# A change to a kernel

A Trainium2 kernel in Tile. Each change is traced through the code before it is run; then its result is given, and at the end why.

## The inputs

From the reference program:

~~~python
D_MODEL = 1024
BATCH = 1
SEQ = 1024
DEPTH = 2
DEC_BATCH = 8
DEC_SEQ = 1
PAST_LEN = 1024
PAGE_SIZE = 128
HEAD_DIM = 64
ROT_DIM = HEAD_DIM // 4
ROPE_THETA = 500000.0
Q_BLOCK = 128
EPS = 1e-6
FOX_HEADS = 8
FOX_WIDTH = FOX_HEADS * HEAD_DIM
RNN_WIDTH = D_MODEL // 2
RNN_BLOCKS = 8
RNN_BLOCK_W = RNN_WIDTH // RNN_BLOCKS
CONV_W = 4
LRU_C = 8.0
DSA_HEADS = D_MODEL // HEAD_DIM
DSA_KV_HEADS = 4
DSA_GROUP = DSA_HEADS // DSA_KV_HEADS
IDX_HEADS = 8
IDX_DIM = 64
TOPK_MAX = 256
D_FF = 4 * D_MODEL
N_FOX_LAYERS = (DEPTH + 1) // 2
N_DSA_LAYERS = DEPTH // 2
AB_SIZES = (FOX_WIDTH, FOX_WIDTH, FOX_WIDTH, FOX_HEADS, RNN_WIDTH, RNN_WIDTH)
C_SIZES = (DSA_HEADS * HEAD_DIM, DSA_KV_HEADS * HEAD_DIM, DSA_KV_HEADS * HEAD_DIM, IDX_HEADS * IDX_DIM, IDX_DIM, IDX_HEADS)
kernel_name = 'hybrid_fox_rglru_dsa_step'
~~~

The reference program's inputs, by name, type and shape:

~~~text
x_prompt: float32 [1, 1024, 1024]
x_sample: float32 [8, 1, 1024]
cache_fox_kv: float32 [1, 80, 128, 2, 8, 64]
cache_fox_logf: float32 [1, 80, 128, 8]
state_lru_conv: float32 [1, 8, 3, 512]
state_lru_h: float32 [1, 8, 512]
cache_dsa_kv: float32 [1, 80, 128, 2, 4, 64]
cache_dsa_idx_k: float32 [1, 80, 128, 64]
page_table: int32 [8, 8]
norm_mix: float32 [2, 1024]
norm_ffn: float32 [2, 1024]
norm_final: float32 [1024]
ab_w_in: float32 [1, 1024, 2568]
ab_b_f: float32 [1, 8]
ab_conv_w: float32 [1, 4, 512]
ab_conv_b: float32 [1, 512]
ab_gate_a_w: float32 [1, 8, 64, 64]
ab_gate_a_b: float32 [1, 512]
ab_gate_x_w: float32 [1, 8, 64, 64]
ab_gate_x_b: float32 [1, 512]
ab_lambda: float32 [1, 512]
ab_w_out: float32 [1, 1024, 1024]
c_w_in: float32 [1, 1024, 2120]
c_idx_norm_g: float32 [1, 64]
c_idx_norm_b: float32 [1, 64]
c_w_out: float32 [1, 1024, 1024]
ffn_w1: float32 [2, 1024, 4096]
ffn_w2: float32 [2, 4096, 1024]
~~~

## The kernel

This version passes the check below. Parts that the changes do not touch are left out, as marked.

~~~python
from contextlib import ExitStack
import numpy as np
import concourse.bass as bass
import concourse.tile as tile
from concourse import mybir
F32 = mybir.dt.float32
F32R = mybir.dt.float32r
BF = mybir.dt.bfloat16
I32 = mybir.dt.int32
AF = mybir.ActivationFunctionType
ALU = mybir.AluOpType
AX = mybir.AxisListType
PSUM = bass.MemoryType.PSUM
DRAM = bass.MemoryType.DRAM
SP = mybir.EngineType.SP
D = 1024
S = 1024
NB = 8
T = S + NB
# ... lines 20 to 24 left out
def _consts():
# ... lines 26 to 35 left out
    C = np.ones((128, T), f)
    Sn = np.zeros((128, T), f)
    for h in (0, 64):
        C[h:h + 8] = cos.T
        C[h + 8:h + 16] = cos.T
        Sn[h:h + 8] = -sin.T
        Sn[h + 8:h + 16] = sin.T
    c["rope_c"], c["rope_s"] = C, Sn
# ... lines 44 to 61 left out
    c["dig"] = (dig & 0xffffffff).astype(np.uint32).view(np.int32)
    return c
def _r(ap):
# ... lines 65 to 79 stand in the diff
        self.vt, self.seq, self.gen, self.waiting = vt, seq, gen, False
class Driver:
    def __init__(self):
        self.flags, self.live, self.now, self.n, self.blocked_on = set(), [], 0.0, 0, []
    def spawn(self, gen):
        self.live.append(Stream(self.now, self.n, gen))
        self.n += 1
# ... lines 87 to 91 left out
    def run(self):
        while self.live:
# ... lines 94 to 96 left out
            for e in self.live:
# ... lines 98 to 112 left out
                self.now = max(self.now, e.vt)
                e.vt += v
                ran = True
# ... lines 116 to 122 stand in the diff
        vp_ = ctx.enter_context(tc.tile_pool(name="v", bufs=NV))
        hp = ctx.enter_context(tc.tile_pool(name="h", bufs=NH))
        cp = ctx.enter_context(tc.tile_pool(name="cst", bufs=1))
        sp = ctx.enter_context(tc.tile_pool(name="sm", bufs=2))
        pb = ctx.enter_context(tc.tile_pool(name="pb", bufs=8, space=PSUM))
        dr = ctx.enter_context(tc.tile_pool(name="dr", bufs=1, space=DRAM))
        def carve(pool, size, tag, cap, shape, dt, name):
            b = 2 if dt == BF else 4
            tag, cap = TAGS.get((tag, name), (tag, cap))
# ... lines 132 to 138 stand in the diff
            return carve(up, UB, "u", NU, shape, dt, name)
        def V(shape, dt=F32, name="v"):
            return carve(vp_, UB // 2, "v", NV, shape, dt, name)
        def H(dt=F32, name="h"):
            return carve(hp, 4 * UB, "h", NH, [128, 4, T], dt, name)
        def bank(name="b"):
            tag, cap = PTAGS.get(name, PTAGS["b"])
            return pb.tile([128, 512], F32, tag=tag, name=name, bufs=cap)
        sml = cp.tile([128, SMALL[-1]], F32, name="small")
        tops, slots = dict(zip("g01", (0, SMALL[0], SMALL[0]))), {}
        def small(area, shape, name, bufs=1, dt=F32):
            n = int(np.prod(shape[1:]))
            if name not in slots:
                slots[name] = [tops[area], 0]
                tops[area] += n * bufs
                assert tops[area] <= (SMALL[0] if area == "g" else SMALL[1]), (area, tops)
            o = slots[name]
# ... lines 156 to 162 stand in the diff
            return nc.scalar.activation(out=out, in_=in_, func=func, **kw)
        def tt(out, a, b, op):
            return nc.vector.tensor_tensor(out=out, in0=a, in1=b, op=op)
        def gt(out, a, b, op):
            return nc.gpsimd.tensor_tensor(out=out, in0=a, in1=b, op=op)
        def ts(out, a, s1, s2=None, op0=ALU.mult, op1=None, **kw):
            if op1 is not None:
# ... lines 170 to 175 left out
        mm = nc.tensor.matmul
        dense = [None]
        def late(i):
            if dense[0] is not None:
                tc.add_manual_dep(i.ins, dense[0], LATER, reason="order")
            return i
        dma = nc.sync.dma_start
        ADD, SUB, MUL, MAX = ALU.add, ALU.subtract, ALU.mult, ALU.max
        def tr(out, in_):
            n = in_.partition_size()
            return nc.tensor.transpose(out, in_, ident[:n, :n])
        def cst(key):
            src = C[key]
            t = small("g", list(src.shape), "c_" + key)
            dma(out=t, in_=src)
            return t
        DR = Driver()
        flags, need, spawn = DR.flags, DR.need, DR.spawn
        def phase(n):
            return "" if n < 25 or 93 <= n < 110 else "f"
        class Weights:
# ... lines 197 to 200 left out
            def load(self, n):
                while self.nl < min(n, len(self.srcs)):
                    src = self.srcs[self.nl]
                    raw = U(list(src.shape), F32, "wraw" + phase(self.nl))
# ... lines 205 to 207 left out
            def split(self, n):
                while self.ns < min(n, len(self.srcs)):
                    self.load(self.ns + 1)
                    raw = self.raw.pop(self.ns)
                    ph = phase(self.ns)
                    hi, lo = U(list(raw.shape), F32R, "whi" + ph), U(list(raw.shape), F32R, "wlo" + ph)
# ... lines 214 to 217 left out
            def get(self):
                self.split(self.ng + 1)
                r = self.hl.pop(self.ng)
# ... lines 221 to 225 left out
        w_ab, w_ao = I["ab_w_in"][0], I["ab_w_out"][0]
        w_ci, w_co = I["c_w_in"][0], I["c_w_out"][0]
# ... lines 228 to 258 left out
        def mm3(ps, pairs, n):
            last = len(pairs) - 1
# ... lines 261 to 277 left out
        dma(out=g0b, in_=bcast(I["norm_mix"][0]))
        dma(out=ident, in_=C["ident"])
# ... lines 280 to 287 left out
        ones = small("g", [128, 128], "ones")
        nc.vector.memset(ones, 1.0)
        X = [None, None]
# ... lines 291 to 293 left out
        def gen_x():
            pend = None
            for i in range(10):
                if i < 9:
                    n = 128 if i < 8 else NB
                    x = xq.pop(0)
                    jk = U([128, D], F32, "xjk")
# ... lines 301 to 305 left out
                if pend is not None:
                    i0, n0, jk0 = pend
                    for a in range(2):
                        p = bank()
                        pv = p.rearrange("p (k t) -> p k t", k=4)
# ... lines 311 to 335 left out
        def nat_out(raw, dst, t, sdst, vs=None, flip=True, vn=None):
            nat = U([128, 8, 128], F32, "nat")
            for a in range(2):
                p = bank()
                pv = p.rearrange("p (i f) -> p i f", i=4)
# ... lines 341 to 405 left out
        class Unit:
# ... lines 407 to 410 left out
            def steps_a(self):
# ... lines 412 to 414 left out
                for t in self.tiles:
                    n = t["n"]
                    lh, ks, s = t["q"](), t["k"], t["s"]()
# ... lines 418 to 436 left out
            def steps_b(self):
                prev = None
                for g in self.groups:
# ... lines 440 to 449 left out
                    prev = (g, ph)
# ... lines 451 to 453 left out
        dma(out=dmaskf, in_=C["dmask"])
# ... lines 455 to 457 left out
        dma(out=bf, in_=I["ab_b_f"].rearrange("a h -> h a"))
# ... lines 459 to 473 left out
        def gen_logf():
# ... lines 475 to 477 left out
            pv = p[:, :72].rearrange("p (i h) -> p i h", h=8)
# ... lines 479 to 535 left out
        def gen_lru_setup():
# ... lines 537 to 552 left out
            pv = p.rearrange("p (c x) -> p c x", c=4)
# ... lines 554 to 583 left out
        def gen_lru():
            yield from need("lru_set")
            for c2 in range(2):
                cts = (2 * c2, 2 * c2 + 1)
                xc, R, IG = {}, {}, {}
# ... lines 589 to 675 left out
        def ev_k(t, c, c0, n, ps):
            if c == 0:
                if t < 3:
                    kt = H(F32R, "kv")
# ... lines 680 to 712 left out
        def fox_units():
# ... lines 714 to 724 left out
            def make(t, j, e):
# ... lines 726 to 757 left out
                def pv(g, ph):
# ... lines 759 to 766 left out
                    ov = pst["o", key][:, e * 256:(e + 1) * 256]
# ... lines 768 to 780 left out
                u = Unit([tile_(0), tile_(1)], groups, pv, start, fin if e else None)
                u.pre = None
                return u
            def merge(o0, o1, rT, t, q0, done):
# ... lines 785 to 787 left out
                md = V([128, 2, 256], F32R, "md")
# ... lines 789 to 810 left out
        def gen_attn(units):
            prev = None
            it = iter(units)
            done = False
            while not done or prev is not None:
                u = None
                while not done and u is None:
                    try:
                        x = next(it)
                    except StopIteration:
                        done = True
                        break
                    if isinstance(x, tuple):
                        if prev is not None and any(f not in flags for f in x[1]):
                            yield from one_round(None, prev)
                            prev = None
                        yield from need(*x[1])
                    else:
                        u = x
                if u is None and prev is None:
                    break
                yield from one_round(u, prev)
                prev = u
        def one_round(u, prev):
            ga, gb = (u.steps_a() if u else None), (prev.steps_b() if prev else None)
            ca, cb = (u.cost_a if u else 1.0), (prev.cost_b if prev else 1.0)
# ... lines 837 to 851 left out
                        gb = None
            if prev and prev.fin:
# ... lines 854 to 859 stand in the diff
            ld, v = nc.values_load_multi_w_load_instructions(
                ptab[0:1, j0:j0 + n], engines=[SP], min_val=0, max_val=NPH - 1,
                skip_runtime_bounds_check_because="page ids index the pool by contract")
            if paged[0] is not None:
                for i in ld:
                    tc.add_manual_dep(i.ins, paged[0], LATER, reason="registers")
            return v
        paged = [None]
        def pdma(**kw):
            paged[0] = dma(**kw).ins.name
# ... lines 870 to 875 left out
        def page_pairs(load, step, lag):
            q = [load(0), load(1)]
            last = None
            for n in range(32):
                x = q.pop(0)
# ... lines 881 to 883 left out
                if last is not None:
                    lag(*last)
                last = (n, x)
                yield 2400.0
# ... lines 888 to 900 stand in the diff
            late(mm(p1, lhsT=tri, rhs=lfv, start=True, stop=True))
            mm(p2, lhsT=ones, rhs=lfv, start=True, stop=True)
# ... lines 903 to 912 left out
            tt(lfx, LF[:8, 8].unsqueeze(1).to_broadcast([8, 8, 8]), bm8x64.rearrange("p (b h) -> p b h", h=8), MUL)
            yield 1000.0
            pmm = bank()
            for g in range(8):
                mm(pmm[:64, 0:1], lhsT=LFd[:, g].rearrange("p b h -> p (b h)"), rhs=ones[:, 0:1], start=(g == 0), stop=False)
            mm(pmm[:64, 0:1], lhsT=lfx.rearrange("p b h -> p (b h)"), rhs=ones[:8, 0:1], start=False, stop=True)
            act(cs[:, 0:1], pmm[:64, 0:1])
            yield from need("q0", "q1", "q2", "q3")
            p = bank()
            for t in range(4):
                tr(p[:8, t * 128:(t + 1) * 128], QD[:, t])
            qn = V([128, 512], F32, "qn")
# ... lines 925 to 930 stand in the diff
                b, g = n // 4, 2 * (n % 4)
                if g == 0:
                    sd["v", b] = pages(8 * b, 8)
# ... lines 934 to 938 left out
                kp = U([128, 2, 512], F32, "kp")
                for e in range(2):
                    pdma(out=kp[:, e], in_=fkv[bass.ds(sd["v", b][g + e], 1), :, 0].rearrange("a s x -> (a s) x"))
                return kp
            def step_k(n, kp):
                b = n // 4
                gt(kp, kp, sd["q", b // 2][:, b % 2].unsqueeze(1).to_broadcast([128, 2, 512]), MUL)
            def lag_k(n, kp):
                b, g = n // 4, 2 * (n % 4)
                nc.vector.tensor_reduce(out=SQ[:, g:g + 2, b], in_=kp.rearrange("p g (h d) -> p g h d", h=8),
                                        axis=AX.X, op=ADD)
# ... lines 950 to 952 left out
            P = U([128, S], F32, "Pd")
            for a in range(2):
                p = bank()
                for g in range(4):
                    late(tr(p[:64, g * 128:(g + 1) * 128], SB[:, 4 * a + g]))
                act(P[:64, a * 512:(a + 1) * 512], p[:64])
            yield 3000.0
            mp = small("0", [64, 8], "mp")
            nc.vector.tensor_reduce(out=mp[:, 0:1], in_=P[:64], axis=AX.X, op=MAX)
            ts(mp[:, 3:4], mp[:, 0:1], -1.0, None, MUL)
            act(P[:64], P[:64], AF.Exp, bias=mp[:, 3:4], accum_out=mp[:, 4:5])
            yield 2500.0
            PT = V([128, 8, 8, 8], F32, "PTd")
            p = bank()
            for g in range(8):
                tr(p[:, g * 64:(g + 1) * 64], P[:64, g * 128:(g + 1) * 128])
            act(PT, p.rearrange("p (g b h) -> p g b h", g=8, b=8))
            yield 1500.0
            def load_v(n):
                b, g = n // 4, 2 * (n % 4)
                if g == 0:
                    sd["v", b] = pages(8 * b, 8)
                vp = U([128, 2, 8, 64], F32, "vp")
                for e in range(2):
                    pdma(out=vp[:, e].rearrange("p h d -> p (h d)"),
                        in_=fkv[bass.ds(sd["v", b][g + e], 1), :, 1].rearrange("a s x -> (a s) x"))
                return vp
            def step_v(n, vp):
                b, g = n // 4, 2 * (n % 4)
                gt(vp, vp, PT[:, g:g + 2, b].unsqueeze(3).to_broadcast([128, 2, 8, 64]), MUL)
            def lag_v(n, vp):
                b, g = n // 4, 2 * (n % 4)
                vf = vp.rearrange("p e h d -> p e (h d)")
                if g == 0:
                    sd["acc"] = V([128, 512], F32, "accd")
# ... lines 988 to 991 left out
                if g == 6:
                    spawn(sum_v(b, sd["acc"]))
            def sum_v(b, acc):
                yield 2500.0
                pmm = bank()
                for t in range(4):
                    mm(pmm[:, t:t + 1], lhsT=acc[:, t * 128:(t + 1) * 128], rhs=ones[:, 0:1], start=True, stop=True)
                act(dec_o[:, :, b], pmm[:, 0:4])
# ... lines 1000 to 1002 left out
            hm = V([128, 4, 64], F32, "hm")
            dma(out=hm, in_=C["hm"])
            sel = V([128, 4, 128], F32, "sel")
# ... lines 1006 to 1013 left out
            pmm = bank()
# ... lines 1015 to 1033 left out
            pmm = bank()
# ... lines 1035 to 1047 left out
        def gen_xT():
# ... lines 1049 to 1051 left out
            for i in range(9):
# ... lines 1053 to 1056 left out
                for a in range(2):
                    p = bank()
                    pv = p.rearrange("p (k t) -> p k t", k=4)
# ... lines 1060 to 1077 left out
        class Norm:
# ... lines 1079 to 1105 left out
            def split(self, g, dh, dl, done):
                yield from self.rstd()
                c0, n = self.c0, self.n
                prev = None
                for m in range(5):
# ... lines 1111 to 1117 left out
                    prev = (l, t, h)
# ... lines 1119 to 1140 left out
        def ffn(ah, al, wait, after):
            hs = {}
# ... lines 1143 to 1185 left out
        QI1 = small("1", [128, 4, 8], "QI1")
        Q1 = small("1", [128, 8, 8], "Q1")
        K1 = small("1", [128, 2, 8], "K1")
        VN1 = small("1", [8, 256], "VN1")
        WI = small("1", [128, 9, 8], "WI")
        KIS = small("1", [64, 8], "KIS")
# ... lines 1192 to 1257 left out
        def post_kw(t, raw):
# ... lines 1259 to 1266 left out
            for a in range(3):
# ... lines 1268 to 1272 left out
                pv = p[:, :384].rearrange("p (i f) -> p i f", i=3)
# ... lines 1274 to 1326 left out
            act(KIS, p[:64, :8])
# ... lines 1328 to 1331 left out
        def gen_idx():
            yield from need("l1.ki")
            st["jk"] = U([128, 2, 1040], BF, "tjk")
            m0 = U([128, 2080], BF, "mask0")
            off = 0
            for i in range(4):
                masks[i] = m0[:, off:off + (i + 1) * 128]
                off += (i + 1) * 128
            dmk = V([128, 128], F32, "dmkt")
            dma(out=dmk, in_=C["dmask"])
            for i in range(2):
                if i:
                    nc.gpsimd.memset(masks[i][:, :i * 128], 0.0)
                nc.gpsimd.tensor_copy(out=masks[i][:, i * 128:(i + 1) * 128], in_=dmk)
                flags.add("l1.m%d" % i)
            for grp in ([2, 3], [4, 5], [6, 7]):
                if grp[0] >= 4:
                    mk = U([128, 2080], BF, "mask%d" % grp[0])
                    w0 = (grp[0] + 1) * 128
                    masks[grp[0]], masks[grp[1]] = mk[:, :w0], mk[:, w0:w0 + (grp[1] + 1) * 128]
                if grp[0] == 2:
                    s2 = U([128, 1040], F32, "sc")
                    sc[2], sc[3] = s2[:, :384], s2[:, 384:896]
                else:
                    for i in grp:
                        sc[i] = U([128, S], F32, "sc")[:, :(i + 1) * 128]
                if grp[0] == 2:
                    for t in range(4):
                        yield from need("l1.qi%d" % t)
                        for i in grp:
                            yield from idx_scores(i, 2 * t, 2)
                else:
                    for i in grp:
                        yield from idx_scores(i, 0, 8)
                for i in grp:
                    w = sc[i].shape[1]
                    nc.gpsimd.affine_select(out=sc[i][:, w - 128:w], in_=sc[i][:, w - 128:w], pattern=[[-1, 128]],
                                            compare_op=ALU.is_ge, fill=LOW, base=0, channel_multiplier=1)
                spawn(top_select(grp, [(sc[i], (i + 1) * 128, masks[i]) for i in grp]))
                flags.add("l1.sc%d" % grp[0])
            flags.add("hx_free")
        def idx_scores(i, h0, nh):
            n = (i + 1) * 128
            q = HX[0][:, 2 + i % 2, :S].rearrange("p (h s) -> p h s", h=8)
            nc.gpsimd.dma_start(out=q[:, h0:h0 + nh],
                                in_=d_qi[h0:h0 + nh, :, i * 128:(i + 1) * 128].rearrange("h r s -> r h s"))
            yield 3000.0
            s = sc[i]
            prev = None
            for h in range(h0, h0 + nh + 1):
                if h < h0 + nh:
                    r = U([128, S], F32, "rl")
                    for k0 in range(0, n, 512):
                        m = min(512, n - k0)
                        p = bank("s")
                        for x in range(2):
                            mm(p[:, :m], lhsT=q[:, h], rhs=kib[x][:, k0:k0 + m], start=(x == 0), stop=(x == 1))
                        act(r[:, k0:k0 + m], p[:, :m], AF.Relu)
                if prev is not None:
                    if h == 1:
                        ts(s[:, :n], prev[:, :n], WI[:, i, 0:1], None, MUL)
                    else:
                        stt(s[:, :n], prev[:, :n], WI[:, i, h - 1:h], s[:, :n], MUL, ADD)
                prev = r
                yield 2 * n / 2.4 + 50
        def top_select(grp, rows):
            na = NACT[grp[0]]
            A = slice(0, na)
            F, cd, d = [small("1", [128, 2], nm, bufs=3, dt=I32) for nm in ("tF", "tcd", "td")]
# ... lines 1401 to 1406 stand in the diff
                                        accum_out=cnt[:, j:j + 1])
            for j in range(2):
                nc.gpsimd.memset(thr[:, j:j + 1], 2 * TOPK - 0.5 - rows[j][1] if j < na else TOPK - 0.5)
            cost = CM[grp[0]] * (n1 / 0.96 + 600)
# ... lines 1411 to 1417 left out
            for b in range(30, -1, -1):
                ts(cd, F, 1 << b, None, ALU.bitwise_xor)
                for j in range(2):
                    if j < na:
                        act(jk[:, 0, :rows[j][1]], rows[j][0], AF.Sign, bias=cd[:, j:j + 1].bitcast(F32),
# ... lines 1423 to 1440 left out
                count(j, thr[:, j:j + 1], ALU.is_gt)
            ts(cnt, cnt, -1.0, float(TOPK), MUL, ADD)
# ... lines 1443 to 1450 stand in the diff
                stt(cu[:, :n], cu[:, :n], cnt[:, j:j + 1], eq[:, :n], ALU.is_le, MUL)
                stt(eq[:, :n], sj, th, cu[:, :n], ALU.is_gt, ADD)
                ts(m[:, :n], eq[:, :n], -1.0, -NEG, ADD, MUL)
                sc.pop(grp[j])
                flags.add("l1.m%d" % grp[j])
                yield 5 * n / 0.96
        def dsa_units():
# ... lines 1458 to 1463 left out
            def make(i, g):
# ... lines 1465 to 1475 left out
                def tile_(hh):
                    c = slice(hh, hh + 1)
                    return dict(n=n, q=lambda: [pst["q", i, g][:, x, hh] for x in range(2)], k=KS[0][:, g],
                                s=lambda: sm[hh], diag=False, bias=masks[i], nb=d["nb"][:, c], ls=d["ls"][:, c])
                groups = [dict(tr=[(hh * 128, lambda hh=hh, kb=kb: sm[hh][:, kb * 128:(kb + 1) * 128]) for hh in range(4)],
                               w=512, kb=kb) for kb in range(i + 1)]
                def pv(gr, ph):
                    kb = gr["kb"]
                    if kb == 0:
                        pst["o", i, g] = bank("o")
                        nc.vector.reciprocal(out=d["ls"], in_=d["ls"])
                        rx = pst["rx", i, g] = V([128, 4, 64], F32, "rx")
                        nc.vector.tensor_copy(out=rx, in_=d["ls"].unsqueeze(2).to_broadcast([128, 4, 64]))
                    for x in range(2):
                        mm(pst["o", i, g], lhsT=VS[0][:, g, kb * 128:(kb + 1) * 128], rhs=ph[:, x],
                           start=(kb + x == 0), stop=(kb == i and x == 1))
                    return 430.0
                def fin():
                    o, rx = pst.pop(("o", i, g)), pst.pop(("rx", i, g))
                    ov = o.rearrange("p (a e q) -> p e a q", a=2, e=2)
                    qs, hx, t0 = slice(i * 128, (i + 1) * 128), g // 2, 2 * g % 4
                    return merge_out(ov[:, 0], ov[:, 1], lambda a: rx[:, 2 * a:2 * a + 2].rearrange("p e d -> p (e d)"),
                                     XH[hx][:, t0:t0 + 2, qs], XL[hx][:, t0:t0 + 2, qs],
                                     "l1.att" if i == 7 and g == 3 else None)
                u = Unit([tile_(hh) for hh in range(4)], groups, pv, start, fin)
                return u
            yield ("need", tuple("l1.%s" % x for x in ["k0", "k1", "v0", "v1"] + ["q%d" % t for t in range(8)] + ["in"]))
# ... lines 1503 to 1510 left out
        dkv = I["cache_dsa_kv"][0].rearrange("n s c h d -> n s c (h d)")
        dki = I["cache_dsa_idx_k"][0]
        NK = S + 1
# ... lines 1514 to 1540 stand in the diff
                v = pages(8 * b, 8)
                ki = HK[:, 3, 512 * (b % 2):512 * (b % 2) + 512].rearrange("p (g x) -> p g x", g=4)
                for g in range(8):
# ... lines 1544 to 1550 stand in the diff
                if b < 8:
                    ki = q.pop(0)
                    if b < 7:
                        q.append(load_ki(b + 1))
                    p = bank()
                    for g in range(4):
                        tr(p[:, g * 128:(g + 1) * 128], ki[:, g])
                    kt = V([128, 512], F32, "kit")
# ... lines 1559 to 1577 stand in the diff
            grp = V([128, 128], F32, "grpc")
            dma(out=grp, in_=C["grp16"])
            ti = [small("1", [128, 1], "tdi%d" % x, dt=I32) for x in range(4)]
# ... lines 1581 to 1583 left out
            jk = st["jk"][:, 1]
# ... lines 1585 to 1588 left out
            for step in range(8):
# ... lines 1590 to 1594 left out
                nc.vector.tensor_scalar(out=jk[:, :NK], in0=scd[:, :NK], scalar1=cd.bitcast(F32), scalar2=None,
# ... lines 1596 to 1599 left out
                late(mm(p[:, 0:1], lhsT=grp, rhs=cn, start=True, stop=True))
# ... lines 1601 to 1608 left out
                tt(Pb, Pb, sh, ALU.bitwise_or)
            tofloat(cd, Pb)
            th = cd.bitcast(F32)
# ... lines 1612 to 1639 stand in the diff
                    load_pg.v = pages(8 * b, 8)
                t = U([128, 4, 256], F32, "kpg")
                for g in range(4):
                    pdma(out=t[:, g], in_=dkv[bass.ds(load_pg.v[4 * a + g], 1), :, c].rearrange("a s x -> (a s) x"))
                return t
            pa = [bank("ka"), bank("kb")]
            q = [load_pg(0, 0)]
            prev = None
            for n in range(17):
                if n < 16:
                    kp_ = q.pop(0)
                    if n < 15:
                        q.append(load_pg(n + 1, 0))
                    kt = U([128, 2, 512], F32, "kt")
                    for kp in range(2):
                        p = bank()
                        for g in range(4):
                            tr(p[:, g * 128:(g + 1) * 128], kp_[:, g, kp * 128:(kp + 1) * 128])
                        act(kt[:, kp], p)
# ... lines 1659 to 1677 stand in the diff
            act(P[:, :NK], P[:, :NK], AF.Exp, bias=mx[:, 0:1], accum_out=mx[:, 1:2])
            yield 4500.0
            nc.vector.reciprocal(out=mx[:, 1:2], in_=mx[:, 1:2])
            ts(P[:, :NK], P[:, :NK], mx[:, 1:2], None, MUL)
            pnb = small("1", [128, 8], "pnb")
            nc.vector.tensor_copy(out=pnb, in_=P[:, S:NK].to_broadcast([128, 8]))
            bp = V([128, 2, 128], F32, "bm8")
            bm8, PN = bp[:8, 0], bp[:8, 1]
            dma(out=bm8, in_=C["bm8x128"])
            yield 1500.0
            PT = U([128, 8, 128], F32, "PT1")
            for a in range(2):
                p = bank()
                for g in range(4):
                    tr(p[:, g * 128:(g + 1) * 128], P[:, (4 * a + g) * 128:(4 * a + g + 1) * 128])
                act(PT[:, 4 * a:4 * a + 4], p.rearrange("p (g x) -> p g x", g=4))
                yield 600.0
            p = bank()
            tr(p[:8, :128], pnb)
            tt(PN, p[:8, :128], bm8, MUL)
# ... lines 1698 to 1728 stand in the diff
                act(XH[a][:, :, S:T], dv)
                tt(XL[a][:, :, S:T], dv, _r(XH[a][:, :, S:T]), SUB)
            flags.add("l1.dec")
        def out1():
# ... lines 1733 to 1736 left out
            X[:] = [H(F32, "x1a"), H(F32, "x1b")]
            for o in range(4):
                old(o)
            def tile_(op, hl, chs, nm=None):
                for c0, n in chs:
                    for e in range(2):
                        es = slice(e * 128, (e + 1) * 128)
# ... lines 1744 to 1750 left out
            for op in range(3):
# ... lines 1752 to 1754 left out
                for e in range(2):
                    xold.pop(2 * op + e)
# ... lines 1757 to 1760 left out
            for c, ch in enumerate(CH):
# ... lines 1762 to 1766 left out
                spawn(nm.split(gn["norm_ffn", 1], XH, XL, "n3.%d" % c))
        def finish(c, nm):
# ... lines 1769 to 1777 left out
            prev = None
            for b in range(len(blocks) + 1):
                if b < len(blocks):
                    t0, m = blocks[b]
                    ps = []
                    for a in range(2):
                        p = bank()
                        for k in range(4):
                            tr(p[:m, k * 128:(k + 1) * 128], X[a][:, k, t0:t0 + m])
                        ps.append(p)
                    if b == 0:
                        for z, (u0, w) in enumerate(blocks):
                            for x in range(2):
                                mm(pr[:w, z:z + 1], lhsT=nm.acc[:, x, u0 - c0:u0 - c0 + w], rhs=ones[:, 0:1],
# ... lines 1792 to 1796 left out
                if prev:
                    t1, m1, z1, ps1 = prev
                    ob = U([128, D], F32, "yo")
                    for a in range(2):
                        asl = slice(a * 512, (a + 1) * 512)
                        stt(ob[:m1, asl], ps1[a][:m1], rs[:m1, z1:z1 + 1], gfb[0][:m1, asl], MUL, MUL)
                    dma(out=O["y_prompt"][0, t1:t1 + m1] if t1 < S else O["y_sample"][:, 0], in_=ob[:m1])
                prev = (t0, m, b, ps)
        gfb = [None]
        def gen_main():
# ... lines 1807 to 1835 left out
                        yield quad(hi, lo, op, e, lambda k: ML[0][:, k], lambda k: ML[1][:, k], c0, n)
            yield from need("fox3", "foxdec")
            XH[:] = [MA[0], ML[0]]
# ... lines 1839 to 1845 stand in the diff
            yield from dense_cols([("kw", 0), ("qi", 0)], ev_raw, "n2")
            for t in range(1, 4):
                yield from dense_cols([("qi", t)], ev_raw)
# ... lines 1849 to 1858 left out
                    W.asp = 0
                yield from dense_cols([("v", t)], ev_raw)
            flags.add("l1.in")
# ... lines 1862 to 1875 stand in the diff
        "c_idx_norm_g", "c_idx_norm_b", "c_w_out", "ffn_w1", "ffn_w2"]
_OUTS = [("y_prompt", (1, 1024, 1024)), ("y_sample", (8, 1, 1024)), ("fox_kv_p", (1, 1, 1024, 2, 8, 64)),
# ... lines 1878 to 1881 left out
def kernel(**inputs):
# ... lines 1883 to 1885 left out
    arrays, I, O, C = {}, {}, {}, {}
    for name in _INS:
        a = np.ascontiguousarray(inputs[name])
        arrays["in_" + name] = a
        I[name] = nc.dram_tensor("in_" + name, a.shape, mybir.dt.from_np(a.dtype), kind="ExternalInput").ap()
    for name, a in _consts().items():
        arrays["c_" + name] = a
# ... lines 1893 to 1899 stand in the diff
~~~

## The check

Each version is built for the chip and then run in the instruction-level simulator with its race detector on. The run must end, and the outputs must be finite and agree with the reference within bounds. A version can fail by a data race, a semaphore race, a deadlock, NaN or inf, wrong values, a read of memory that it has not written, or a refusal by the build. The simulator fills memory that was never written with NaN and refuses most reads of bytes that still belong to an earlier tile. Tile gives a tile its slot at its first write; tiles of one tag take their slots in the order in which the code first writes them, while other ready work may be reordered; a deadlock over slots is found when the kernel is built.

## Change 1, to the kernel above

~~~diff
--- before.py
+++ after.py
@@ -65,15 +65,16 @@
     return ap.bitcast(F32)
 LATER = mybir.DependencyInfo(mybir.DependencyClass.NoSync, mybir.DependencyReason.SCHED_ONLY)
 BLOCK = "blocked"
+REG = None
 NU, NV, NH = 22, 6, 6
 UB = 4160
 SMALL = 760, 1960
 TAGS = {}
-PTAGS = {"d": ("bd", 8), "s": ("bs", 8), "t": ("bt", 8), "o": ("bo", 8), "b": ("bb", 8), "r": ("bb", 8), "dp": ("bb", 8)}
+PTAGS = {"d": ("bd", 8), "s": ("bs", 3), "t": ("bt", 3), "o": ("bo", 2), "b": ("bb", 4), "r": ("bb", 4), "dp": ("bb", 4)}
 PTAGS.update({k: ("bl", 2) for k in ("ia", "ib", "ka", "kb", "do")})
 WP, DY = 0, 2200.0
 NACT = {2: 2, 4: 1, 6: 1}
-CM = {2: 2, 4: 3, 6: 4}
+CM = {2: 2, 4: 3, 6: 5}
 class Stream:
     __slots__ = ("vt", "seq", "gen", "waiting")
     def __init__(self, vt, seq, gen):
@@ -116,7 +117,7 @@
                 break
             if not ran:
                 raise RuntimeError("all streams are blocked: %s" % self.blocked_on)
-def build(tc, I, O, C):
+def build(tc, I, O, C, upto=99):
     nc = tc.nc
     with ExitStack() as ctx:
         up = ctx.enter_context(tc.tile_pool(name="u", bufs=NU))
@@ -132,7 +133,7 @@
             t = pool.tile([128, size // b], dt, tag=tag, name=name, bufs=cap)
             v = t[:, :int(np.prod(shape[1:]))]
             if len(shape) > 2:
-                ax = "abc"[:len(shape) - 1]
+                ax = "abcd"[:len(shape) - 1]
                 v = v.rearrange("p (%s) -> p %s" % (" ".join(ax), " ".join(ax)), **dict(zip(ax, shape[1:])))
             return v
         def U(shape, dt=F32, name="u"):
@@ -156,7 +157,7 @@
             v = sml[:shape[0], o[0] + n * (o[1] % bufs):o[0] + n * (o[1] % bufs) + n]
             o[1] += 1
             if len(shape) > 2:
-                ax = "abc"[:len(shape) - 1]
+                ax = "abcd"[:len(shape) - 1]
                 v = v.rearrange("p (%s) -> p %s" % (" ".join(ax), " ".join(ax)), **dict(zip(ax, shape[1:])))
             return v if dt == F32 else v.bitcast(dt)
         def act(out, in_, func=AF.Copy, **kw):
@@ -854,6 +855,8 @@
                 spawn(prev.fin())
         ptab = cp.tile([1, 64], I32, name="ptab")
         dma(out=ptab, in_=I["page_table"].rearrange("b p -> (b p)").rearrange("(a n) -> a n", a=1))
+        pidx = cp.tile([64, 1], I32, name="pidx")
+        dma(out=pidx, in_=I["page_table"].rearrange("b p -> (b p)").rearrange("(n a) -> n a", a=1))
         fkv = I["cache_fox_kv"][0].rearrange("n s c h d -> n s c (h d)")
         NPH = fkv.shape[0]
         def pages(j0, n):
@@ -888,13 +891,18 @@
             lag(*last)
         def gen_fox_dec():
             yield from need("n0.2")
+            rows = U([128, 128, 8], F32, "LFr")
+            nc.gpsimd.indirect_dma_start(
+                out=rows[:64].rearrange("p s h -> p (s h)"), out_offset=None,
+                in_=I["cache_fox_logf"][0].rearrange("n s h -> n (s h)"),
+                in_offset=bass.IndirectOffsetOnAxis(ap=pidx[:, :1], axis=0))
+            yield 12000.0
             LFd = U([128, 8, 8, 8], F32, "LFd")
-            for b in range(8):
-                v = pages(8 * b, 8)
-                for g in range(8):
-                    pdma(out=LFd[:, g, b, :], in_=I["cache_fox_logf"][0, bass.ds(v[g], 1)].rearrange("a s h -> (a s) h"))
-                yield 4000.0
-            yield 15000.0
+            p = bank()
+            for h in range(8):
+                late(tr(p[:, h * 64:(h + 1) * 64], rows[:64, :, h]))
+            act(LFd, p.rearrange("p (h b g) -> p g b h", h=8, b=8))
+            yield 3000.0
             lfv = LFd.rearrange("p g b h -> p (g b h)")
             SB = U([128, 8, 64], F32, "SB")
             p1, p2 = bank(), bank()
@@ -925,6 +933,7 @@
             act(qn[:8], p[:8])
             yield 1500.0
             dma(out=d_qn, in_=qn[:8])
+            yield 15000.0
             SQ = U([128, 8, 8, 8], F32, "SQ")
             sd = {}
             def load_k(n):
@@ -1401,6 +1410,8 @@
             cnt, thr = small("1", [128, 2], "tcnt", bufs=3), small("1", [128, 2], "tthr", bufs=3)
             n1 = rows[1][1]
             jk = st["jk"]
+            cu = U([128, S], F32, "tcu")
+            nc.gpsimd.memset(cu[:, 0:1], 0.0)
             def count(j, th, op):
                 sj, n = rows[j][:2]
                 nc.vector.tensor_scalar(out=jk[:, 1, :n], in0=sj, scalar1=th, scalar2=None, op0=op, op1=ADD,
@@ -1443,8 +1454,7 @@
             yield cost
             for j, (sj, n, m) in enumerate(rows):
                 th = thr[:, j:j + 1]
-                eq = U([128, S], F32, "teq")
-                cu = U([128, S], F32, "tcu")
+                eq = jk[:, 1]
                 ts(eq[:, :n], sj, th, None, ALU.is_equal)
                 nc.vector.tensor_tensor_scan(out=cu[:, :n], data0=eq[:, :n], data1=eq[:, :n], initial=0.0,
                                              op0=ADD, op1=MAX)
@@ -1514,27 +1524,31 @@
         def gen_dsa_dec():
             yield from need("l1.sc2")
             HK = HX[1]
-            qix = HK[:, 0, :1024].rearrange("p (e b c) -> p e b c", e=2, b=8)
+            qix = HK[:, 0, :128].rearrange("p (b e h) -> p b e h", b=8, e=2)
             nc.gpsimd.memset(qix, 0.0)
-            yield 2500.0
             for e in range(2):
-                qf = qix[:, e].rearrange("p b c -> p (b c)")
-                for h in range(8):
-                    act(qf[e * 64:(e + 1) * 64, h:h + 7 * 72 + 1:72], QI1[(h % 2) * 64:(h % 2) * 64 + 64, h // 2])
-                yield 800.0
+                for z in range(2):
+                    act(qix[e * 64:(e + 1) * 64, :, e, z::2],
+                        QI1[z * 64:z * 64 + 64].rearrange("p t b -> p b t"))
+            yield 1000.0
             bm128 = V([128, 128], F32, "bm128")
             dma(out=bm128[:64], in_=C["bm64x128"])
             wx8 = small("1", [8, 8, 8], "wx8")
             tt(wx8, WI[:8, 8].unsqueeze(1).to_broadcast([8, 8, 8]), bm8x64.rearrange("p (b h) -> p b h", h=8), MUL)
             yield 500.0
+            qs = HK[:64, 0, 128:192]
+            tt(qs.rearrange("p (b h) -> p b h", b=8), qix[:64, :, 0], KIS.unsqueeze(2).to_broadcast([64, 8, 8]), MUL)
+            yield 500.0
             p = bank()
-            mm(p[:64, 0:1], lhsT=wx8.rearrange("p b h -> p (b h)"), rhs=ones[:8, 0:1], start=True, stop=True)
-            for b in range(8):
-                mm(p[:64, 8:9], lhsT=qix[0:64, 0, b], rhs=KIS[:, b:b + 1], start=(b == 0), stop=(b == 7))
+            wf = wx8.rearrange("p b h -> p (b h)")
+            mm(p[:64, 0:1], lhsT=wf, rhs=ones[:8, 0:1], start=True, stop=True)
+            mm(p[:64, 8:9], lhsT=qs, rhs=ones[:64, 0:1], start=True, stop=True)
+            mm(p[:, 64:128], lhsT=ones[:8], rhs=wf, start=True, stop=True)
             wc = small("1", [64, 2], "wc")
             act(wc[:, 0:1], p[:64, 0:1])
-            R = HK[:, 1]
-            act(R[:64, S:S + 1], p[:64, 8:9], AF.Relu)
+            act(wc[:, 1:2], p[:64, 8:9], AF.Relu)
+            wB = HK[:, 0, 192:256].rearrange("p (b h) -> p b h", b=8)
+            act(wB, p[:, 64:128].rearrange("p (b h) -> p b h", b=8))
             yield 500.0
             ts(bm128[:64], bm128[:64], wc[:, 0:1], None, MUL)
             def load_ki(b):
@@ -1544,7 +1558,8 @@
                     pdma(out=ki[64 * (g % 2):64 * (g % 2) + 64, g // 2],
                         in_=dki[bass.ds(v[g], 1)].rearrange("a (s e) d -> (a s) (e d)", e=2))
                 return ki
-            pa = [bank("ia"), bank("ib")]
+            pa = bank("ia")
+            pv = pa.rearrange("p (g b x) -> p g b x", g=4, b=8)
             q = [load_ki(0)]
             last = None
             for b in range(9):
@@ -1559,19 +1574,37 @@
                     act(kt, p)
                     yield 450.0
                 if last is not None:
+                    for g in range(4):
+                        mm(pv[:, g, b - 1], lhsT=last[:, g * 128:(g + 1) * 128],
+                           rhs=qix[:, b - 1].rearrange("p e h -> p (e h)"), start=True, stop=True)
+                    yield 1500.0
+                last = kt
+            R = HK[:, 1, :512]
+            act(R, pa, AF.Relu)
+            yield 800.0
+            for g in range(4):
+                rg = R[:, g * 128:(g + 1) * 128].rearrange("p (b e h) -> p b e h", b=8, e=2)
+                tt(rg, rg, wB.unsqueeze(2).to_broadcast([128, 8, 2, 8]), MUL)
+            sT = HK[:, 0, 256:320]
+            nc.vector.tensor_reduce(out=sT, in_=R.rearrange("p (x h) -> p x h", h=8), axis=AX.X, op=ADD)
+            yield 1200.0
+            rep = HK[:, 3, :1024].rearrange("p (g e b r) -> p g e b r", g=4, e=2, b=8)
+            for g in range(4):
+                act(rep[:, g], sT[:, g * 16:(g + 1) * 16].rearrange("p (b e) -> p e b", e=2).unsqueeze(3)
+                    .to_broadcast([128, 2, 8, 16]))
+            yield 1200.0
+            scd = HK[:, 2]
+            for a in range(2):
+                p = bank()
+                for g in range(2):
                     for e in range(2):
-                        mm(pa[e][:64], lhsT=qix[:, e, b - 1], rhs=last, start=(b == 1), stop=(b == 8))
-                    yield 2500.0
-                last = kt
-            Rv = R[:64, :S].rearrange("p (x e) -> p e x", e=2)
-            for e in range(2):
-                act(Rv[:, e], pa[e][:64], AF.Relu)
-            yield 1500.0
-            scd = HK[:, 2]
-            for k0, w in ((0, 512), (512, 512), (S, 1)):
-                p = bank()
-                mm(p[:, :w], lhsT=bm128[:64], rhs=R[:64, k0:k0 + w], start=True, stop=True)
-                act(scd[:, k0:k0 + w], p[:, :w])
+                        tr(p[:, (2 * g + e) * 128:(2 * g + e + 1) * 128],
+                           rep[:, 2 * a + g, e].rearrange("p b r -> p (b r)"))
+                act(scd[:, a * 512:(a + 1) * 512].rearrange("p (g r e) -> p g e r", g=2, e=2),
+                    p.rearrange("p (g e r) -> p g e r", g=2, e=2))
+            p = bank()
+            mm(p[:, 0:1], lhsT=bm128[:64], rhs=wc[:, 1:2], start=True, stop=True)
+            act(scd[:, S:NK], p[:, 0:1])
             yield 1500.0
             dig = small("1", [128, 8], "digc", dt=I32)
             dma(out=dig, in_=C["dig"])
@@ -1612,28 +1645,29 @@
             nc.vector.tensor_scalar(out=jk[:, :NK], in0=scd[:, :NK], scalar1=th, scalar2=None, op0=ALU.is_gt, op1=ADD,
                                     accum_out=cn)
             ts(cn, cn, -1.0, float(TOPK), MUL, ADD)
-            eq, cu = U([128, 1040], F32, "deq"), U([128, 1040], F32, "dcu")
+            eq, cu = HK[:, 0], HK[:, 1]
             ts(eq[:, :NK], scd[:, :NK], th, None, ALU.is_equal)
             yield 2500.0
             nc.vector.tensor_tensor_scan(out=cu[:, :NK], data0=eq[:, :NK], data1=eq[:, :NK], initial=0.0, op0=ADD, op1=MAX)
             stt(cu[:, :NK], cu[:, :NK], cn, eq[:, :NK], ALU.is_le, MUL)
             yield 3500.0
             stt(eq[:, :NK], scd[:, :NK], th, cu[:, :NK], ALU.is_gt, ADD)
-            dm = cu
+            dm = V([128, 1040], BF, "dm")
             ts(dm[:, :NK], eq[:, :NK], -1.0, -NEG, ADD, MUL)
             flags.add("hk_free")
             yield 2000.0
             yield from need(*["l1.q%d" % t for t in range(8)], "l1.k0", "l1.k1", "l1.v0", "l1.v1", "l1.in")
-            QX = [U([128, 1024], F32, "QX%d" % e) for e in range(2)]
+            qx = V([128, 2, 2, 8, 16], F32, "QX")
+            QX = qx[:, 0]
+            nc.gpsimd.memset(qx, 0.0)
             for kp in range(2):
-                nc.gpsimd.memset(QX[kp], 0.0)
-                yield 2500.0
                 for sub in range(2):
-                    for g in range(4):
-                        h = (2 * kp + sub) * 4 + g
-                        act(QX[kp][sub * 64:(sub + 1) * 64, h:h + 7 * 144 + 1:144],
-                            Q1[(h % 2) * 64:(h % 2) * 64 + 64, h // 2])
-                yield 800.0
+                    h0 = (2 * kp + sub) * 4
+                    for z in range(2):
+                        act(QX[sub * 64:(sub + 1) * 64, kp, :, h0 + z:h0 + 4:2],
+                            Q1[z * 64:z * 64 + 64, h0 // 2:h0 // 2 + 2].rearrange("p t b -> p b t"))
+                tt(qx[:, 1, kp], QX[:, kp], K1[:, kp].unsqueeze(2).to_broadcast([128, 8, 16]), MUL)
+            yield 2000.0
             def load_pg(n, c):
                 b, a = n // 2, n % 2
                 if a == 0:
@@ -1659,19 +1693,28 @@
                         yield 450.0
                 if prev is not None:
                     b, a = (n - 1) // 2, (n - 1) % 2
-                    for kp in range(2):
-                        mm(pa[a], lhsT=QX[kp][:, b * 128:(b + 1) * 128], rhs=prev[:, kp],
-                           start=(b + kp == 0), stop=(b + kp == 8))
-                    yield 1700.0
+                    for g in range(4):
+                        for kp in range(2):
+                            c0 = g * 128 + b * 16 + kp * 8
+                            mm(pa[a][:, c0:c0 + 8], lhsT=prev[:, kp, g * 128:(g + 1) * 128],
+                               rhs=QX[:, kp, b, kp * 8:kp * 8 + 8], start=True, stop=True)
+                    yield 1000.0
                 prev = kt
-            pmm = bank()
-            for b in range(8):
-                for kp in range(2):
-                    mm(pmm[:, 0:1], lhsT=QX[kp][:, b * 128:(b + 1) * 128], rhs=K1[:, kp, b:b + 1],
-                       start=(b + kp == 0), stop=(b + kp == 8))
+            sT = U([128, 2, 512], F32, "sT")
+            for a in range(2):
+                act(sT[:, a], pa[a])
+            yield 1500.0
             P = U([128, 1040], F32, "Pd1")
-            for k0, w, pp in ((0, 512, pa[0]), (512, 512, pa[1]), (S, 1, pmm)):
-                tt(P[:, k0:k0 + w], pp[:, :w], dm[:, k0:k0 + w], ADD)
+            for a in range(2):
+                p = bank()
+                for g in range(4):
+                    tr(p[:, g * 128:(g + 1) * 128], sT[:, a, g * 128:(g + 1) * 128])
+                tt(P[:, a * 512:(a + 1) * 512], p, dm[:, a * 512:(a + 1) * 512], ADD)
+                yield 600.0
+            p = bank()
+            for kp in range(2):
+                mm(p[:, 0:1], lhsT=qx[:, 1, kp].rearrange("p b h -> p (b h)"), rhs=ones[:, 0:1], start=(kp == 0), stop=(kp == 1))
+            tt(P[:, S:NK], p[:, 0:1], dm[:, S:NK], ADD)
             mx = small("1", [128, 2], "mxd")
             nc.vector.tensor_reduce(out=mx[:, 0:1], in_=P[:, :NK], axis=AX.X, op=MAX)
             ts(mx[:, 0:1], mx[:, 0:1], -1.0, None, MUL)
@@ -1698,31 +1741,24 @@
             yield 500.0
             pt_ = bank("do")
             q = [load_pg(0, 1), load_pg(1, 1)]
-            prev = None
-            for b in range(9):
-                if b < 8:
-                    vps = [q.pop(0), q.pop(0)]
-                    if b < 7:
-                        q += [load_pg(2 * b + 2, 1), load_pg(2 * b + 3, 1)]
-                    po = bank("dp")
-                    hs = slice(b * 16, b * 16 + 16)
-                    mm(po[:16, :256], lhsT=PN[:, hs], rhs=VN1, start=True, stop=False)
+            for b in range(8):
+                vps = [q.pop(0), q.pop(0)]
+                if b < 7:
+                    q += [load_pg(2 * b + 2, 1), load_pg(2 * b + 3, 1)]
+                for kp in range(2):
+                    hs, ks = slice(b * 16 + kp * 8, b * 16 + kp * 8 + 8), slice(kp * 128, (kp + 1) * 128)
+                    po = pt_[:, hs]
+                    mm(po, lhsT=VN1[:, ks], rhs=PN[:, hs], start=True, stop=False)
                     for g in range(8):
-                        mm(po[:16, :256], lhsT=PT[:, g, hs], rhs=vps[g // 4][:, g % 4], start=False, stop=(g == 7))
-                    ob = V([128, 256], F32, "dob")
-                    act(ob[:16], po[:16, :256])
-                if prev is not None:
-                    for kp in range(2):
-                        tr(pt_[:, ((b - 1) * 2 + kp) * 16:((b - 1) * 2 + kp + 1) * 16], prev[:16, kp * 128:(kp + 1) * 128])
-                prev = ob
-                yield 4000.0
+                        mm(po, lhsT=vps[g // 4][:, g % 4, ks], rhs=PT[:, g, hs], start=False, stop=(g == 7))
+                yield 6000.0
             DO = small("1", [128, 8, 8], "DO")
-            ov = pt_[:, :256].rearrange("p (b k h) -> p k h b", b=8, k=2)
+            ov = pt_[:, :128].rearrange("p (b h) -> p h b", b=8)
             for kp in range(2):
                 for sub in range(2):
-                    for g in range(4):
-                        h = (2 * kp + sub) * 4 + g
-                        act(DO[(h % 2) * 64:(h % 2) * 64 + 64, h // 2], ov[sub * 64:(sub + 1) * 64, kp, h])
+                    h0 = (2 * kp + sub) * 4
+                    for z in range(2):
+                        act(DO[z * 64:z * 64 + 64, h0 // 2:h0 // 2 + 2], ov[sub * 64:(sub + 1) * 64, h0 + z:h0 + 4:2])
             yield 1500.0
             for a in range(2):
                 dv = DO[:, 4 * a:4 * a + 4]
@@ -1839,7 +1875,11 @@
             XL[:] = [MA[1], ML[1]]
             yield from chunk_outer(lambda k: MA[0][:, k], lambda k: MA[1][:, k],
                                    lambda c, nm: nm.split(gn["norm_ffn", 0], XH, XL, "n1.%d" % c))
+            if upto <= 0:
+                return
             yield from ffn(XH, XL, "n1", after_ffn0)
+            if upto <= 1:
+                return
             RT[:] = [U([128, T], F32, "ropc"), U([128, T], F32, "rops")]
             dma(out=RT[0], in_=C["rope_c"])
             dma(out=RT[1], in_=C["rope_s"])
@@ -1862,14 +1902,21 @@
             yield from need("l1.att", "l1.dec")
             W.asp, W.al = 1, 2
             yield from out1()
+            if upto <= 2:
+                return
             gfb[0] = U([128, D], F32, "gfb")
             dma(out=gfb[0], in_=bcast(I["norm_final"]))
             yield from ffn(XH, XL, "n3", finish)
         for g in (gen_x(), gen_main(), gen_norms(), gen_lru_setup(), gen_lru(), gen_attn(fox_units()), gen_fox_dec(), gen_xT()):
             spawn(g)
-        for g in (gen_idx(), gen_attn(dsa_units()), gen_dsa_dec()):
-            spawn(g)
+        if upto > 1:
+            for g in (gen_idx(), gen_attn(dsa_units()), gen_dsa_dec()):
+                spawn(g)
         DR.run()
+        print("TOPS", tops)
+        if upto <= 2:
+            for a in range(2):
+                dma(out=O["dbg"][a], in_=X[a])
 _INS = ["x_prompt", "x_sample", "cache_fox_kv", "cache_fox_logf", "state_lru_conv", "state_lru_h", "cache_dsa_kv",
         "cache_dsa_idx_k", "page_table", "norm_mix", "norm_ffn", "norm_final", "ab_w_in", "ab_b_f", "ab_conv_w",
         "ab_conv_b", "ab_gate_a_w", "ab_gate_a_b", "ab_gate_x_w", "ab_gate_x_b", "ab_lambda", "ab_w_out", "c_w_in",
@@ -1893,7 +1940,7 @@
         C[name] = nc.dram_tensor("c_" + name, a.shape, mybir.dt.from_np(a.dtype), kind="ExternalInput").ap()
     for name, shape in _OUTS:
         O[name] = nc.dram_tensor("out_" + name, shape, F32, kind="ExternalOutput").ap()
-    with tile.TileContext(nc, schedule_with_timeline_sim=True, auto_bufs=True) as tc:
+    with tile.TileContext(nc) as tc:
         build(tc, I, O, C)
     r = run_bass_kernel_spmd(nc, [arrays], core_ids=[0])
     return tuple(r.results[0]["out_" + name] for name, _ in _OUTS)
~~~

### Trace

1. The hunks in order:
   - PTAGS caps become bd 8, bs 3, bt 3, bo 2, bb 4; bl stays 2. `CM[6]` becomes 5.
   - `build` gains `upto=99`. The view helpers accept four free axes.
   - New constant tile `pidx` [64,1] I32.
   - Fox log-f: 64 page DMAs become one indirect gather into `rows`, plus eight transposes into one bank. `d_qn` is followed by a longer yield.
   - `top_select`: `cu` is allocated early, and `eq` becomes `jk[:, 1]` in bf16.
   - Sparse decode indexer: compact `qix`, `qs`, `wB`; one "ia" bank instead of "ia" and "ib"; new `sT`, `rep`; `eq`/`cu` move into HK; `dm` becomes a V tile in bf16.
   - Sparse decode attention: `QX` becomes a V tile; scores are computed transposed and turned back; outputs accumulate in `pt_`.
   - `upto` exits and a print. The context becomes `tile.TileContext(nc)`, without `schedule_with_timeline_sim` and `auto_bufs`.

2. Gather. `pidx` comes from `(n a) -> n a`, so row j holds page j = 8b+g. `rows[:64]` takes 64 rows of 1024 floats, 4096 bytes, inside UB 4160. For h=0 the transpose reads [64,128] and writes `p[:, 0:64]`; h=3 writes 192:256; h=7 writes 448:512. The bank holds column h*64+b*8+g, and `"p (h b g) -> p g b h"` matches `LFd`. Partitions 64 to 127 of `rows` are never read. GpSimd may issue indirect DMAs, and its target is SBUF. This closes.

3. `top_select`. Is bf16 too narrow for `eq`? It holds 0 or 1, and then the sum of two disjoint 0/1 indicators, so it is exact. The running count lives in `cu`, fp32. `jk[:, 1]` is 1040 wide against n at most 1024. `count` writes `jk[:, 1]` before this block, and decode uses `st["jk"][:, 1]` as a scratch output. Inside one j the code from the equality to the mask has no printed yield, so another stream cannot insert a write in program order, and Tile orders the accesses. The early memset makes `cu` take its slot sooner; the scan writes `:n` before any read. No value fault.

4. Indexer operands. `qix` columns are b*16+e*8+h. For e=0, z=1, `qix[0:64, :, 0, 1::2]` is [64,8,4] and QI1[64:128] rearranged is [64,8,4]. The memset comes first. `qs` has 64 columns from `qix[:64, :, 0]` and KIS broadcast to [64,8,8]. `mm(p[:, 64:128], lhsT=ones[:8], rhs=wf)` has K=8, M=128, N=64. The three matmuls are complete single groups in disjoint columns. By the Trainium skill's PSUM page a start clears the bits and not the data, so columns 0 and 8 survive.

5. Indexer loop. b=1 processes `last` of page group 0 and writes `pv[:, g, 0]`, 16 columns; b=4 writes index 3; b=8 writes index 7. 4*8*16 = 512 columns, all written before `act(R, pa, AF.Relu)`. Each group is complete, so the repeated starts destroy nothing. `sT` has 64 columns, g*16+b*2+e. `rep[:, g]` is [128,2,8,16], and a transpose of `rep[:, g, e]` gives partition b*16+r. `scd` places position g*256+2r+e, which agrees with the `(s e) d` load. Column S comes from `bm128` times `wc[:, 1:2]`, already relu'd. `rep` reuses the `ki` area only after the last load's transposes, a dependency Tile tracks. This closes.

6. Selection tail. `HK[:, 0]` and `HK[:, 1]` replace the two U tiles; `qix`, `sT`, `R` and `wB` have no printed later read. `dm` in bf16 is 1040*2 = 2080 bytes, exactly UB//2. It is written before `hk_free` is added.

7. Attention. `QX` needs 2*2*8*16*4 = 2048 bytes of 2080. For kp=1, sub=1, h0=12: z=0 writes heads 12 and 14, and z=1 writes 13 and 15, from Q1 tiles 6 and 7; the shapes are [64,8,2]. Score columns c0 = g*128+b*16+kp*8 run to 504+8 = 512. A head group kp only needs its own `QX` half, whose other rows are zero. The turn-back puts b*16+h on partitions, as `dm` has it. The new-token score sums `qx[:, 1, kp]` over both kp in one group.

8. Output. For b=0, kp=0, `po = pt_[:, 0:8]`; the last is 120:128. Each group runs start, seven middle matmuls and a stop before the next group starts in the same bank, so no open group is cleared. `VN1[:, ks]` is [8,128] and `PN[:, hs]` is [8,8]. `ov` reads `(b h)` over 128 columns, all written. Values hold.

9. SBUF with fixed counts: u 22*4160 = 91520; v 6*2080 = 12480; h 6*16640 = 99840; `small` 1960*4 = 7840; `ptab` 256. The sum is 211936. `pidx` adds 4 bytes before padding; even at 128 the printed total is 212064, below about 208 KiB. Any constant tile on a left-out line is not counted. SBUF alone does not decide.

10. PSUM with fixed counts. `bank` calls `pb.tile([128, 512], F32, tag=tag, name=name, bufs=cap)`. Each tile is 2048 bytes, one full bank, and each tag owns its `bufs` slots. Printed calls use `bank()` for bb, `bank("s")` for bs, `bank("o")` for bo, and "ia", "ka", "kb", "do" for bl. That is 4+3+2+2 = 11 banks before counting bt or bd. The PSUM page gives 8 banks per partition, 16 KiB; 11 banks are 22 KiB.

11. Does some other line reconcile this? The version before asks for 8 in each of bb, bs and bo and 2 for bl, at least 26 banks, and builds. Its context has `auto_bufs=True`, the printed argument that bears on buffer counts. The pool is one `pb`, opened once for the whole build, so its tags do not live in separate scopes. The change deletes that argument, so the caps stand as plain per-tag counts. Lowering them from 8 to 4, 3 and 2 does not bring even the visible tags to 8. How the builder sizes tags with the option off is not printed beyond the rule that a tag shares its own `bufs` slots; under that rule the pool does not fit.

12. Remaining lines. The `upto <=` tests are all false at 99, so `O["dbg"]` is never reached, and `print("TOPS", tops)` is harmless. If the PSUM pool were somehow accepted, the early `cu` and the V tiles `dm` and `QX`, held long among 6 V slots, would leave a slot deadlock as a lesser risk.

13. Weighing. The new arithmetic, layouts and accumulation groups close. The first fault met is at build: the PSUM pool asks for at least 11 banks where 8 exist, once automatic buffer sizing is gone. Slot deadlock ranks behind it. The forecast is a refusal for lack of space.

Verdict before the run: the build refuses it (chance of passing: 23 in 100).

### Result

The version was refused by the build.

~~~text
ValueError: Not enough space for pool "pb" with 44 kb per partition, max_allocated=0 in MemoryType.PSUM. There was 8 banks left
  Pool allocated at kernel.py:128
  line 1944, in kernel: build(tc, I, O, C)
  line 122, in build: with ExitStack() as ctx:
~~~

## Trying a fix

Steps 10 and 11 of the trace found this fault. The message's 44 kb for pool "pb" is 22 banks of 2 KiB, which is bd 8, bs 3, bt 3, bo 2, bb 4 and bl 2, against 8 banks left. The bare `tile.TileContext(nc)` sets it off.

~~~diff
--- before.py
+++ after.py
@@ -1941,5 +1941,5 @@
     for name, shape in _OUTS:
         O[name] = nc.dram_tensor("out_" + name, shape, F32, kind="ExternalOutput").ap()
-    with tile.TileContext(nc) as tc:
+    with tile.TileContext(nc, schedule_with_timeline_sim=True, auto_bufs=True) as tc:
         build(tc, I, O, C)
     r = run_bass_kernel_spmd(nc, [arrays], core_ids=[0])
~~~

The version before asks for 42 banks under `auto_bufs=True` and builds, so 22 should build with both context arguments back. The caps, layouts and gather of the change stay. What remains open is a slot deadlock: bb falls to 4 and bo to 2, `cu` is held from the start of `top_select`, and `dm` and `qx` hold V slots for long. The arithmetic closed in the trace, so passing is likelier than not. Chance of passing: 72 in 100.

The patched version passed the check.

The run confirms that with both context arguments back the change builds and passes under its lowered caps, so no slot deadlock followed; it was not run on a chip. The patch cures the fault for the check, and gives up only the plain `tile.TileContext(nc)`. It restores two arguments together, so neither is proven alone to be the one needed. Fixed caps that sum to 8 banks would be another place to mend, untried.

## Why change 1 failed

The rule is that tiles of one tag share that tag's own `bufs` slots, and that with the caps taken as plain counts the tags of all PSUM pools open at once must together fit 8 banks. The size and number of the banks come from the Trainium skill's PSUM page; the refusal comes from the build. Before the change the context's two arguments protected these lines, since larger caps built under them. That `auto_bufs=True` is the one that sizes the tags is likely from its name; no run separates the two.

On a chip. The build refuses this version, so no program exists and nothing reaches a chip.

The trace in hindsight. The forecast of a refusal for lack of space was right, and steps 10 and 11 decided it. Step 10 left bt and bd uncounted, and its lower bound was already enough. Step 11 rested partly on a guess about the builder with the option off, and the refusal bears it out. Step 9 counted only the printed constant tiles, and the refusal names PSUM only. Step 12's lesser risk, a slot deadlock from the early `cu`, `dm` and `QX`, concerns lines that the patched version keeps, and it passed with both arguments restored.

To carry over. When a change removes `auto_bufs=True` from the context, add up the `bufs` of all tags in the PSUM pools that are open at once, one bank for each [128, 512] F32 tile, and compare the sum with 8. Where the caps stand as plain counts, lowered caps that still exceed 8 together do not make the pool fit.
